# A change to a kernel

A Trainium2 kernel in Tile. Each change is traced through the code before it is run; then its result is given, and at the end why.

## The inputs

From the reference program:

~~~python
D_MODEL = 1024
BATCH = 1
SEQ = 1024
DEPTH = 1
GRID_W = 64
CTX_LEN = 256
N_MIXERS = 3
N_MOD = 6
NORM_EPS = 1e-6
FFN_HIDDEN = ((8 * D_MODEL + 3 * 256 - 1) // (3 * 256)) * 256
S5_GROUP_CH = 16
S5_GROUPS = D_MODEL // S5_GROUP_CH
S5_STATE = 64
SSD_D_INNER = 2 * D_MODEL
SSD_HEADDIM = 64
SSD_HEADS = SSD_D_INNER // SSD_HEADDIM
SSD_GROUPS = 8
SSD_HPG = SSD_HEADS // SSD_GROUPS
SSD_STATE = 128
SSD_CONV = 5
SSD_CHUNK = 128
SSD_BC_DIM = 2 * 2 * SSD_GROUPS * SSD_STATE
SSD_CONV_DIM = SSD_D_INNER + SSD_BC_DIM
SSD_IN_DIM = SSD_D_INNER + SSD_CONV_DIM + 2 * SSD_HEADS
NA_HEADS = 16
NA_HEAD_DIM = D_MODEL // NA_HEADS
NA_ROWS = 8
NA_COLS = 16
N_S5 = (DEPTH + N_MIXERS - 1) // N_MIXERS
N_SSD = (DEPTH + N_MIXERS - 2) // N_MIXERS
N_NA = (DEPTH + N_MIXERS - 3) // N_MIXERS
kernel_name = "hybrid_s5_ssd_natten_prefix_dit"
F32 = jnp.float32
~~~

The reference program's inputs, by name, type and shape:

~~~text
x: float32 [1, 1024, 1024]
c: float32 [1, 1024]
ctx: float32 [1, 256, 1024]
c_ctx: float32 [1024]
ada_w: float32 [1, 1024, 6144]
ada_b: float32 [1, 6144]
norm_mix: float32 [1, 1024]
norm_ffn: float32 [1, 1024]
norm_final: float32 [1024]
ffn_w1: float32 [1, 1024, 2816]
ffn_w3: float32 [1, 1024, 2816]
ffn_w2: float32 [1, 2816, 1024]
s5_lam_re: float32 [1, 2, 64, 64]
s5_lam_im: float32 [1, 2, 64, 64]
s5_log_step: float32 [1, 2, 64]
s5_b_re: float32 [1, 2, 64, 64, 16]
s5_b_im: float32 [1, 2, 64, 64, 16]
s5_c_re: float32 [1, 2, 64, 16, 64]
s5_c_im: float32 [1, 2, 64, 16, 64]
s5_d: float32 [1, 1024]
s5_w_glu: float32 [1, 1024, 1024]
s5_b_glu: float32 [1, 1024]
ssd_w_in: float32 [0, 1024, 8256]
ssd_conv_w: float32 [0, 5, 6144]
ssd_conv_b: float32 [0, 6144]
ssd_dt_bias: float32 [0, 2, 32]
ssd_a_log: float32 [0, 2, 32]
ssd_d: float32 [0, 32]
ssd_norm: float32 [0, 2048]
ssd_w_out: float32 [0, 2048, 1024]
na_w_qkv: float32 [0, 1024, 3072]
na_w_o: float32 [0, 1024, 1024]
na_rpb: float32 [0, 16, 15, 31]
~~~

## The kernel

This version passes the check below. Parts that the changes do not touch are left out, as marked.

~~~python
import math
from contextlib import ExitStack
from itertools import chain
import numpy as np
import concourse.bass as bass
import concourse.tile as tile
from concourse import mybir
F32 = mybir.dt.float32
R32 = mybir.dt.float32r
I32 = mybir.dt.int32
AF = mybir.ActivationFunctionType
OP = mybir.AluOpType
AX = mybir.AxisListType
P = 128
D = 1024
SEQ = 1024
CTX = 256
FH = 2816
NFT = FH // P
T = 8
G = 64
HC = 16
NS = 64
EPS = 1e-6
MAGIC = 12582912.0
HOWS = "YPYP YPYP YEYE YPYE"
ZEN = "VVSVSVSV"
PROG1 = ("A22 G1 B0 A26 A30 C01 O0 C03 q1 A34 K0 A38 A42 C10 A46 A50 K1 L2 C11 O2 C12 C13 A54 A58 T0 T1 T2 T3 G2 F10 K2 R0 P0 Y0 Y1 F11 K3 L3 R1 P1 Y2 Y3 T4 T5 T6 T7 q2 C20 A64 M0 C21 R2 P2 Y4 Y5 C22 M1 R3 P3 Y6 Y7 C23 G3 q3 C30 K4 K5 T8 T9 T10 T11 C31 C32 C33 F30 F31 O6 K6 R4 P4 Y8 Y9 K7 T12 T13 R5 P5 Y10 Y11 T14 T15 w0 l1 M2 m0 w1 R6 S6 R7 S7 X6 Y12 Y13 X7 Y14 Y15")
PROG2 = ("Z0 N0 Z1 Z2 D0 Z3 N1 D1 Z4 H0 H1 N2 D2 Z5 H2 N3 D3 Z6 H3 N4 Z7 D4 H4 I0 J0 N5 D5 I1 J1 H5 W0 W1 N6 D6 I2 J2 H6 I3 J3 W2 W3 x0 x1 x2 x3 N7 D7 I4 J4 H7 V1 b0 w20 w21 l1 I5 J5 g03 g13 I6 J6 g23 g05 g15 I7 J7 V2 g26 x10 x11 x12 x13")
NS1, NS2 = 46, 3
LOG2E = 1.4426950408889634
LN2H = 0.693359375
LN2L = -2.12194440e-4
TWO_PI_1 = 6.28125
TWO_PI_2 = float(np.float32(2 * math.pi - 6.28125))
TWO_PI_3 = 2 * math.pi - 6.28125 - TWO_PI_2
def s5_ffn_kernel(tc, a, out):
    nc = tc.nc
    V, S, E, PE, SY = nc.vector, nc.scalar, nc.gpsimd, nc.tensor, nc.sync
    ctx = ExitStack()
    with ctx:
        ctx.enter_context(tc.manual_schedule())
        sb = ctx.enter_context(tc.tile_pool(name="sb", bufs=1))
        def region(tag, kb, dt=F32):
            return sb.tile([P, int(kb * 256)], dt, tag=tag, name=tag)
        def view(reg, kb, shape, parts=P):
            off = int(round(kb * 256))
            n = int(np.prod(shape))
            v = reg[:parts, off:off + n]
            if len(shape) > 1:
                names = "abcdef"[:len(shape)]
                v = v.rearrange(f"p ({' '.join(names)}) -> p {' '.join(names)}",
                                **{k: d for k, d in zip(names, shape)})
            return v
        ENG = {"S": S, "V": V, "E": E}
        R0 = region("r0", 7)
        RA = region("ra", 80.5)
        RU = region("ru", 40)
        RC = [region(f"c{i}", 16) for i in range(4)]
        RXa, RXc = region("rxa", 8), region("rxc", 8)
        RW = region("rw", 6)
        def bc(ap, axis, n):
            sh = list(ap.shape)
            sh.insert(axis, n)
            return ap.unsqueeze(axis).to_broadcast(sh)
        def tt(o, x, y, op, eng=V):
            eng.tensor_tensor(out=o, in0=x, in1=y, op=op)
        def stt(o, x, s, y, op0, op1, eng=V):
            eng.scalar_tensor_tensor(out=o, in0=x, scalar=s, in1=y, op0=op0, op1=op1)
        def ts(o, x, s1, op0, s2=None, op1=None, eng=V):
            if op1 is None:
                eng.tensor_scalar(out=o, in0=x, scalar1=s1, scalar2=None, op0=op0)
            else:
                eng.tensor_scalar(out=o, in0=x, scalar1=s1, scalar2=s2, op0=op0, op1=op1)
        MUL, ADD, SUB = OP.mult, OP.add, OP.subtract
        pos = [0.0]
        def small(shape, parts=P):
            v = view(R0, pos[0], shape, parts)
            pos[0] += int(np.prod(shape)) / 256
            assert pos[0] <= 7, pos[0]
            return v
        cpk = small([HC + 3 * P + HC + 4 + T + 16 + 8])
        ident, blk, sel = (cpk[:, HC + i * P:HC + (i + 1) * P] for i in range(3))
        o_ = HC + 3 * P
        pat, sgn, msk = cpk[:, o_:o_ + HC], cpk[:, o_ + HC:o_ + HC + 4], cpk[:, o_ + HC + 4:o_ + HC + 12]
        sc2 = cpk[:, o_ + HC + 12:o_ + HC + 28].rearrange("p (k r) -> p k r", r=2)
        dcol = cpk[:, o_ + HC + 28:o_ + HC + 36]
        modb = small([6, T])[:, 0:2]
        nrm = small([2, T])
        S5 = int(round(pos[0] * 256))
        cols = small([2, 2, G])
        LS = small([2, 3, G])
        KD = small([2, 4, 2, HC])[:, 0]
        scs, sc3 = small([8, 2]), small([8, 3])
        rsb, mod2, epsc = small([P + 32]), small([2, T]), small([2])
        mcol = small([4, T])
        ssq, ss2, rt, rtt = small([T, 4]), small([T]), small([T]), small([T])
        frs = small([T])
        STB = 20.125
        STQ = [view(RA, STB * q + 0.125, [160, 2, 16]) for q in range(4)]
        STE = view(RA, 0, [4, 161, 2, 16]).rearrange("p q c r e -> p c q r e")[:, 1:]
        U = view(RU, 0, [G, 160])
        Y = view(RU, 0, [8, T, P])
        CL = [view(r, 0, [2, 2, 8, T, HC]) for r in RC]
        dr = ctx.enter_context(tc.tile_pool(name="dram", bufs=1, space=bass.MemoryType.DRAM))
        psA = tc.tile_pool(name="psA", bufs=1, space=bass.MemoryType.PSUM, reuse_waits="tile")
        pA = psA.__enter__()
        def pool(name):
            p_ = tc.tile_pool(name=name, bufs=1, space=bass.MemoryType.PSUM, reuse_waits="tile")
            return p_, p_.__enter__()
        prow = pA.tile([P, 512], F32, tag="r3", name="prow")
        LTa = pA.tile([P, 512], F32, tag="r0", name="lta")
        LTb = pA.tile([P, 512], F32, tag="r1", name="ltb")
        lbt = pA.tile([P, 512], F32, tag="r4", name="lbt")
        V.memset(prow, 0.0)
        psW, pW = pool("psW")
        NW = [4]
        def pw(shape=(4, P)):
            return pW.tile([P] + list(shape), F32, tag="w", name="pw", bufs=NW[0])
        def pv2():
            return pW.tile([P, 2, 512], F32, tag="v", name="pv", bufs=2)
        lamp = view(RA, 0, [3, G])
        SY.dma_start(lamp, a["lam"])
        X, Xc = U[:, :, 32:160], U[:, :, 0:32]
        xr = a["x"].rearrange("(c s) d -> c s d", s=T)
        for h in range(4):
            SY.dma_start(X[:, 16 * h:16 * h + 16], a["xT"][:, 16 * h:16 * h + 16])
        ctxT = view(RXa, 0, [G, 32])
        SY.dma_start(ctxT, a["ctxT"])
        S.dma_start(cpk, a["cpk"])
        S.dma_start(modb, a["modb"])
        S.dma_start(nrm, a["nrm"])
        BXY = view(RC[0], 0, [2, 2, 2, 16, HC])
        SY.dma_start(BXY[:, 0], a["bxy"][:, 0])
        stage = [[view(r, kb, [2, 512]) for r, kb in ((RC[3], 0), (RC[3], 4), (RC[2], 0), (RC[2], 4), (RC[0], 8), (RC[0], 12),
                                                      (RA, 34), (RA, 38))],
                 [view(RA, 42 + 4 * i, [2, 512]) for i in range(8)]]
        adaw = a["ada_w"]
        def ada1_load(h):
            for k in range(8):
                SY.dma_start(stage[h][k], adaw[k * P:(k + 1) * P, 0:2048].rearrange("p (b n) -> p b n", b=2)[:, :, 512 * h:512 * h + 512])
        ada1_load(0)
        SY.dma_start(BXY[:, 1], a["bxy"][:, 1])
        ada1_load(1)
        def ps_(i):
            return (LTa, lbt)[i // 8][:, G * (i % 8):G * (i % 8) + G]
        def t_(i):
            return view(RA, 0.75 + 0.25 * i, [G])
        V.memset(epsc[:, 0:1], EPS)
        V.memset(epsc[:, 1:2], 1.0)
        S.activation(scs, sc2, AF.Silu)
        V.memset(sc3, 0.0)
        V.tensor_copy(sc3[:, :, 1], scs[:, :, 0])
        junk = [view(RC[1 + 2 * (i // 4)], 4 * (i % 4) + 8 * (i // 4), [2, 512]) for i in range(6)]
        psx, psc = pw([4, P]), pw([16, 32])
        def ada1(h, *ks):
            for k in ks:
                for b in range(2):
                    i = 2 * b + h
                    PE.matmul(prow[32 * i:32 * i + 2], scs[:, k], stage[h][k][:, b], start=k == 0, stop=k == 7, tile_position=(0, 32 * i))
        for i in range(10):
            src = X[:, 8 * i:8 * i + 8] if i < 8 else ctxT[:, 32 * i - 256:32 * i - 224]
            jk, po = junk[i % 6], psx if i < 8 else psc
            S.activation(jk.rearrange("p a b -> p (a b)").rearrange("p (g c) -> p g c", c=src.shape[2]), src, AF.Square)
            tt(jk[:, 0], jk[:, 0], jk[:, 1], ADD, E)
            PE.matmul(po.rearrange("p g c -> p (g c)"), blk, jk[:, 0], start=i % 8 == 0, stop=i in (7, 9))
            if i == 8:
                ada1(0, 0)
        rsx, rsc = rsb[:, 0:P], rsb[:, P:P + 32]
        cid = view(RA, 13.5, [2, P])
        E.tensor_copy(cid.rearrange("p d (j n) -> p d j n", j=2), bc(ident.rearrange("p (d n) -> p d n", d=2), 2, 2))
        lre, lim, lst = lamp[:, 0], lamp[:, 1], lamp[:, 2]
        k2, k1, p1, dt, k4, kp, pp, sp, cs, pr, lrep, limp, r2p, snp, ta_, tb_ = [ps_(i) for i in range(16)]
        k3, r1, pw2, be, al, rp, r2, u2, pw3, sn, q1, q2, tc_, td_ = [t_(i) for i in range(14)]
        E7 = [1 / 5040, 1 / 720, 1 / 120, 1 / 24, 1 / 6, 0.5, 1.0]
        V.tensor_copy(lrep, lre)
# ... lines 177 to 193 left out
        SC = [(-1) ** j / math.factorial(2 * j + 1) for j in range(7)]
        CC = [(-1) ** j / math.factorial(2 * j) for j in range(8)]
# ... lines 196 to 221 left out
        stt(pp, pw3, -1.0, pp, ADD, ADD)
        stt(q1, cs, 1.0, sn, ADD, MUL)
        stt(q2, sn, -2.0, snp, MUL, MUL)
        ts(q1, q1, 2.0, MUL)
        PWF = view(RXa, 0, [T, 2, 2, 32])
        PW = view(RA, 76.5, [8, 2, G])
        CP = view(RA, 5.5, [T, 2, G])
# ... lines 229 to 231 left out
        LQ = [t.rearrange("p (r e) -> p r e", e=G) for t in (LTa[:, 0:192], LTa[:, 192:384])]
        qi = PW[:, 0, 1]
        stt(pr, q2, 1.0, pp, ADD, MUL)
        stt(qi, pp, 1.0, q1, ADD, MUL)
        tt(pr, pr, q2, ADD)
        tt(ta_, qi, limp, MUL)
        ts(PW[:, 0, 0], pr, 1.0, ADD)
# ... lines 239 to 241 left out
        tt(r1, ta_, tc_, ADD)
        tt(q1, tb_, td_, SUB)
        tt(CP[:, 0, 0], r1, k2, MUL)
        tt(CP[:, 0, 1], q1, k2, MUL)
        def cmul(o, x, tmps=(LTa, view(RXc, 0, [256]))):
            m = x.shape[1]
            a_, b_ = (t[:, :128 * m].rearrange("p (m r n) -> p m r n", m=m, r=2) for t in tmps)
            yr, yi = (bc(bc(yb[:, i], 1, 2), 1, m) for i in range(2))
            tt(a_, x, yr, MUL)
            tt(b_, x[:, :, ::-1], yi, MUL)
            tt(o[:, :, 0], a_[:, :, 0], b_[:, :, 0], SUB)
            tt(o[:, :, 1], a_[:, :, 1], b_[:, :, 1], ADD)
        def dup(pt, src):
            for d in range(2):
                sl = slice(64 * d, 64 * d + 64)
                for j in range(2):
                    PE.matmul(pt[64 * j:64 * j + 64, :, sl], ident[:, sl], src(d), start=True, stop=True)
# ... lines 259 to 271 left out
        LB = view(RC[2], 8, [2, T, P])
        def lb_dup(d, i, pt):
            pt = pt.rearrange("p (s g) -> p s g", s=T)
            PE.matmul(pt, cid[:, d], CP[:, :, i] if d else CP[:, ::-1, i], start=True, stop=True)
            S.activation(LB[:, i, :, G * d:G * d + G], pt, AF.Copy, scale=sgn[:, 0:1] if i else 1.0)
# ... lines 277 to 282 left out
        def pw_mul(o, x, y):
            m = x.shape[1]
            a_, b_ = (view(RA, kb, [m, 2, G]) for kb in (42, 43))
            yr, yi = (bc(bc(y[:, i], 1, 2), 1, m) for i in range(2))
            tt(a_, x, yr, MUL, E)
            tt(b_, x[:, :, ::-1], yi, MUL, E)
            tt(o[:, :, 0], a_[:, :, 0], b_[:, :, 0], SUB, E)
            tt(o[:, :, 1], a_[:, :, 1], b_[:, :, 1], ADD, E)
        LH = view(RXc, 0, [2, 3, G])
        SQ = [LS[:, 0], view(RXa, 7.25, [3, G]), LH[:, 0], LH[:, 1], LS[:, 1]]
        def power8():
            pt = pv2()[:, 0, 0:128].rearrange("p (r q d e) -> p r q d e", r=2, q=8, d=2)
            for gp in range(2):
                for d in range(2):
                    sl = slice(64 * d, 64 * d + 64)
                    PE.matmul(pt[64 * gp:64 * gp + 64, :, :, d], ident[:, sl],
                              PW[:, 7].rearrange("p r (q e t) -> p r q e t", q=8, t=2)[:, :, :, :, gp], start=True, stop=True)
            pt = pt.rearrange("p r q d e -> p r (q d e)")
            S.copy(SQ[0][:, 0::2], pt)
            S.activation(SQ[0][:, 1], pt[:, 1], AF.Copy, scale=-1.0)
            S.copy(LQ[0], SQ[0])
# ... lines 304 to 316 left out
        def pw_full(n):
            pt = pv2()[:, 0].rearrange("p (t i d a) -> p t i d a", t=4, i=2, d=2)
            for gp in range(2):
                for d in range(2):
                    PE.matmul(pt[64 * gp:64 * gp + 64, :, :, d], ident[:, 64 * d:64 * d + 64], PW[:, 4 * n:4 * n + 4, :, gp::2],
                              start=True, stop=True)
            S.copy(PWF[:, 4 * n:4 * n + 4], pt)
        PMUL = (1, 3, 5, 6, 8, 10, 13)
        def bd(hb):
            return divmod((0, 2, 1, 3)[hb] if hb < 4 else hb, 2)
# ... lines 327 to 329 left out
        BB = view(RC[3], 8, [2, G, HC])
        def bls(hb):
            return BL1[hb % 5], BL2[hb % 3]
        def bl_make(hb, o2=None):
            if hb >= 16:
                return
            b, d = bd(hb)
            es = slice(64 * d + 8 * b, 64 * d + 8 * b + 8)
            for i in range(2):
                l_ = bc((LBP[hb][:, i] if hb in LBP else LB[:, i, :, es]).rearrange("p s g -> p g s"), 3, HC)
                tt(o2 if i and o2 is not None else bls(hb)[i], bc(BXY[:, b // 2 % 2, i, d, 8 * (b % 2):8 * (b % 2) + 8], 2, T), l_, MUL, E if hb in PMUL else V)
        LBP = {}
        def lb_psum(hb, eng=V):
            n, o = {0: (0, 0), 2: (0, 128), 4: (1, 384), 7: (0, 0), 9: (0, 128), 11: (1, 384), 12: (2, 384), 14: (0, 0),
                    15: (0, 128)}[hb]
            bank = (lbt, LTa, tq)[n]
            b, d = bd(hb)
            LBP[hb] = bank[:, o:o + 128].rearrange("p (i s g) -> p i s g", i=2, s=T)
            src = LB[:, :, :, 64 * d + 8 * b:64 * d + 8 * b + 8]
            if eng is S:
                S.copy(LBP[hb], src)
            else:
                eng.tensor_copy(LBP[hb], src)
        def bl_sum(hb):
            if 4 <= hb < 16:
                E.dma_start(bls(hb)[0], bls(hb)[1], accum_op=ADD)
            elif hb < 4:
                tt(bls(hb)[0], bls(hb)[0], bls(hb)[1], ADD, E)
# ... lines 358 to 372 left out
        def bb_copy(hb):
            b, d = bd(hb)
            S.copy(BB[:, d, 8 * b:8 * b + 8], bls(hb)[0][:, :, 7 if d == 0 else 0])
        r4, mx = view(RA, 74, [4, P]), view(RA, 76, [2, 2, 32])
        def mix_rows():
            S.copy(r4, prow.rearrange("p (m n) -> p m n", m=4))
        def mix_turn():
            for m in range(4):
                PE.transpose(prow[:, P * m:P * m + P], r4[:, m], ident)
        def mix_scale(h):
            hs, pt = slice(4 * h, 4 * h + 4), prow.rearrange("p (m n) -> p m n", m=4)
            for r in range(2):
                tt(cb[:, r, :, hs], pt.rearrange("p m (b j q) -> p b j m q", b=2, j=2)[:, :, h, :, r], modb[:, 0:2, hs], ADD)
            stt(cb[:, :, 1, hs], cb[:, :, 1, hs], 1.0, bc(nrm[:, 0, hs], 1, 2), ADD, MUL)
            for r in range(2):
                tt(mx[:, r].rearrange("p b (j g) -> p b j g", g=T), bc(cb[:, r, :, hs], 3, T), bc(bc(msk, 1, 4), 1, 2), MUL)
        pcol = prow[:, 0:128].rearrange("p (r b g) -> p r b g", r=2, b=2)
        def mix_sel(h):
            PE.matmul(colp[:, :, 32 * h:32 * h + 32], sel, mx[:, 0], start=True, stop=True)
            PE.matmul(pcol, sel, mx, start=True, stop=True)
        def mix_cols(h, eng=V):
            o = cols[:, :, :, 32 * h:32 * h + 32]
            if eng is S:
                S.copy(o, pcol)
            else:
                eng.tensor_copy(o, pcol)
        def u_ctx(b):
            gs = slice(8 * b, 8 * b + 8)
            tt(Xc[:, gs], Xc[:, gs], bc(cols[:, 1, 1, gs], 2, 32), MUL, E)
            tt(Xc[:, gs], Xc[:, gs], bc(cols[:, 1, 0, gs], 2, 32), ADD, E)
        def rs_lat(b):
            if b < 8:
                gs = slice(8 * b, 8 * b + 8)
                tt(X[:, gs], X[:, gs], bc(rsp, 1, 8), MUL)
        def u_act(b, n0, n1):
            for g in range(8 * b + n0, 8 * b + n1):
                S.activation(X[:, g], X[:, g], AF.Identity, bias=cols[:, 0, 0, g:g + 1], scale=cols[:, 0, 1, g:g + 1])
        def u_lat(b, n0=0):
            gs = slice(8 * b + n0, 8 * b + 8)
            tt(X[:, gs], X[:, gs], bc(colp[:, 1, gs], 2, P), MUL)
            tt(X[:, gs], X[:, gs], bc(colp[:, 0, gs], 2, P), ADD)
# ... lines 414 to 421 left out
        def ada_load(m):
            while ada_at[0] < min(64, m):
                i = ada_at[0]
                h, k, b = i // 32, i // 4 % 8, i % 4
                c0 = (2 + b) * D + 512 * h
                SY.dma_start(stg[i], adaw[k * P:(k + 1) * P, c0:c0 + 512])
                ada_at[0] += 1
        def ada(n):
            if ada_at[1] == 0:
                for b in range(4):
                    PE.matmul(pm[32 * b:32 * b + 2], ident[0:8, 2 * b:2 * b + 2], abr, start=True, stop=False, tile_position=(0, 32 * b))
            for i in range(ada_at[1], n):
                while ada_at[0] < 64 and was[ada_at[0]] < i:
                    ada_load(ada_at[0] + 1)
                h, k, b = i // 32, i // 4 % 8, i % 4
                PE.matmul(pm[32 * b:32 * b + 2], sc3[:, k, 1 - h:3 - h], stg[i], start=False, stop=i >= 60, tile_position=(0, 32 * b))
                ada_at[1] += 1
# ... lines 439 to 497 left out
        def rot_ops(dst, src, lq, e0, eng, tmps):
            n, ne = dst.shape[1], dst.shape[3]
            ta, tb = (t[:, :2 * n * ne].rearrange("p (s r e) -> p s r e", r=2, e=ne) for t in tmps)
            return [lambda: tt(ta, src, bc(bc(lq[:, 0, e0:e0 + ne], 1, 2), 1, n), MUL, eng),
                    lambda: tt(tb, src[:, :, ::-1], bc(lq[:, 1:3, e0:e0 + ne], 1, n), MUL, eng),
                    lambda: tt(dst, dst, ta, ADD, eng),
                    lambda: tt(dst, dst, tb, ADD, eng)]
        def rot(*args):
            for op in rot_ops(*args):
                op()
        def rots(*args):
            for a_ in args:
                rot(*a_, V, (LTb, lbt[:, 256:512]))
        ptmp = [view(RW, 4 + i, [256]) for i in range(2)]
        PS = [view(RXc, 3 + 4 * i, [T, 2, 16]) for i in range(2)]
        def pw_sums(i):
            gs = slice(16 * i, 16 * i + 16)
            tt(PS[i], PWF[:, :, 0, :, gs], PWF[:, :, 1, :, gs], ADD, E)
            if i == 0:
                tt(PWF[:, :, 1, :, gs], PWF[:, :, 1, :, gs], PWF[:, :, 0, :, gs], SUB, E)
            else:
                for d, gs, neg in ((slice(0, 2), slice(16, 24), True), (slice(0, 1), slice(24, 32), False), (slice(1, 2), slice(24, 32), True)):
                    re, im = PWF[:, :, 0, d, gs], PWF[:, :, 1, d, gs]
                    tt(im, re if neg else im, im if neg else re, SUB, E)
        def pair(hb, eng):
            b, d = bd(hb)
            e = 8 * (b % 2) + 4 * d
            st = STQ[b // 2][:, :, :, e:e + 4]
            a_ = (st[:, 33:96:2], st[:, 32:95:2], LQ[0] if eng is V else LS[:, 0], 16 * (b // 2) + e)
            if eng is V:
                rots(a_)
            else:
                rot(*a_, E, ptmp)
        def ctx_tree(q, ps, e0=0, e1=16, eng=V):
            st = STQ[q]
            for p in ps:
                w = 2 << p
                lq = SQ[p] if eng is E else LQ[p]
                a_ = (st[:, w - 1:32:w, :, e0:e1], st[:, w // 2 - 1:32:w, :, e0:e1], lq, 16 * q + e0)
                if eng is V:
                    rots(a_)
                else:
                    rot(*a_, E, ptmp)
        def products(ta, tb, src, lq):
            lq = lq.rearrange("p r (q e) -> p q r e", q=4)
            tt(ta, src, bc(lq[:, :, 0], 2, 2), MUL)
            tt(tb, src[:, :, ::-1], lq[:, :, 1:3], MUL)
        def ctx_last():
            ta, tb = (t[:, :128].rearrange("p (q r e) -> p q r e", r=2, q=4) for t in (LTb, tq))
            products(ta, tb, STE[:, 15], LQ[4])
            tt(STE[:, 31], STE[:, 31], ta, ADD)
            tt(STE[:, 31], STE[:, 31], tb, ADD)
        Cs = [view(RXc, kb, [3, 2, 8, HC]) for kb in (0, 4)]
        def cs_load(q, eng=SY):
            eng.dma_start(Cs[q % 2][:, 0:2], a["cxy"][:, q])
        def cs_sign(q):
            c1 = Cs[q % 2][:, 1].rearrange("p d g h -> p (d g h)")
            S.activation(c1, c1, AF.Copy, scale=-1.0)
        def cs_sum(q):
            c0, c1, c2 = (Cs[q % 2][:, i].rearrange("p d g h -> p (d g h)") for i in range(3))
            tt(c2, c0, c1, SUB, E)
        MB = view(RXa, 0, [D])
        def cl_ops(q, d):
# ... lines 561 to 563 left out
            def prod(i, o):
                tt(o, bc(Cs[q % 2][:, (2, 1, 0)[i], d], 2, T), bc(fac[i][:, ::1 - 2 * d].rearrange("p t a -> p a t"), 3, HC), MUL, E)
            def add(o, how, last):
                if how == "P":
                    for h in range(2):
                        hs, pc = slice(4 * h, 4 * h + 4), pw([512])
                        for i, src in enumerate((o, ct)):
                            PE.matmul(pc, ident, src[:, hs].rearrange("p g t h -> p (g t h)"), start=i == 0, stop=i == 1)
                        S.activation(o[:, hs].rearrange("p g t h -> p (g t h)"), pc, AF.Copy, scale=-1.0 if last else 1.0)
                elif how == "Y":
                    E.dma_start(o, ct, accum_op=ADD)
                else:
                    tt(o, o, ct, SUB if last else ADD, E)
            h0, h1 = HOWS.split()[q][2 * d:2 * d + 2]
            return [lambda: prod(0, ct), lambda: prod(1, o0), lambda: add(o0, h0, False), lambda: prod(2, o1), lambda: add(o1, h1, True)]
        PPAIR = (3, 5, 7, 8, 9, 11, 13, 14, 15)
        UACT = {1: (2, 0, 4), 2: (2, 4, 8), 3: (3, 0, 4), 4: (3, 4, 8)}
        UACT.update({5 + i: (4 + i // 2, 4 * (i % 2), 4 * (i % 2) + 4) for i in range(8)})
        UCTX = {1: 2, 3: 3, 6: 4, 7: 5, 9: 6, 11: 7}
        RSL = {0: 2, 1: 3, 3: 4, 5: 5, 6: 6, 8: 7}
        ADA1 = {0: (0, 1), 1: (2, 3, 4), 2: (5, 6, 7)}
        ADA2 = {10: 12, 11: 14, 12: 16, 13: 18, 15: 22}
        BLTR = {0: (), 1: (2, 3), 2: (4,)}
        CTREE = {4: [(0, [0], 0, 8)], 5: [(0, [0], 8, 16)], 6: [(0, [1, 2, 3])],
# ... lines 588 to 592 left out
        CLP = {(0, d): cl_ops(0, d) for d in range(2)}
        CL0 = [CLP[0, d].pop(i) for d, i in ((0, 0), (0, 0), (0, 0), (1, 0), (1, 0), (1, 0))]
        CLAT = {12: 1}
        for hb in range(16):
# ... lines 597 to 614 left out
            if hb == 4:
                mix_cols(1)
                tq = pA.tile([P, 512], F32, tag="r3", name="tq")
# ... lines 618 to 667 left out
        pm = pW.tile([P, 512], F32, tag="m", name="pm")
# ... lines 669 to 675 left out
        ltc = pA.tile([P, 512], F32, tag="r4", name="ltc")
        st1, st2 = (t[:, 384:512].rearrange("p (q r e) -> p q r e", r=2, q=4) for t in (LTb, ltc))
        sf = [LTa[:, 384:448], LTa[:, 448:512]]
        def zeros(t):
            S.copy(t, cpk[:, 0:1].to_broadcast([P, 15 * HC]))
            return t
        kt = zeros(pA.tile([P, 15 * HC], F32, tag="r3", name="kt"))
        KX = [cpk[:, HC + P:HC + P + 15 * HC], cols.rearrange("p a b g -> p (a b g)")[:, 0:15 * HC]]
        KX += [view(RW, 4 + i, [15 * HC]) for i in range(2)]
        KQ = [view(RA, STB * (2 + i // 2) + 2 * (i % 2), [4, P]) for i in range(4)]
        KD_ = [dr.tile([P, 4, 15 * HC], F32, tag=f"kd{q}", name=f"kd{q}") for q in range(4)]
        BBn = [view(r, kb, [2, 2, 16, HC]) for r, kb in ((RC[3], 8), (RXa, 4))]
        def bb_turn(h):
            pts = []
            for ri in range(2):
                pt = pw([2, 16, HC])
                pts.append(pt)
                for gp in range(2):
                    ps = slice(64 * ri, 64 * ri + 64)
                    PE.matmul(pt[64 * gp:64 * gp + 64].rearrange("p d a h -> p (d a) h"), ident[ps, ps],
                              BB[ps, :, 32 * h + gp:32 * h + 32:2].rearrange("p d a h -> p d a h"), start=True, stop=True)
            return pts
        def bb_put(h, pts):
            for ri in range(2):
                S.copy(BBn[h][:, ri], pts[ri])
        def bb(q, d, ri, a_):
            return BBn[q // 2][:, ri, d, 8 * (q % 2) + a_]
# ... lines 703 to 722 left out
        def toeplitz(u):
            q, gi = divmod(u, 4)
            rows = KD_[q][32 * gi:32 * gi + HC]
            n = 15 * HC
            src = bass.AP(rows.tensor, rows.offset, [[HC, T], [n, 4 * HC], [1, P]])
            SY.dma_start(KQ[u % 4], src)
        def fill_ops(q, h, j):
            st = STQ[q][:, :, :, 8 * h:8 * h + 8]
            o = rot_ops(st[:, 32 + 8 * j:39 + 8 * j:2], st[:, 31 + 8 * j:38 + 8 * j:2], LQ[0], 16 * q + 8 * h, V, sf)
            return [o[0], o[2], o[1], o[3]]
        def both_ops(c, e0):
            es, lq = slice(e0, e0 + 8), LQ[0].rearrange("p r (q e) -> p q r e", q=4)
            ta, tb = (t.rearrange("p (q r e) -> p q r e", q=4, r=2) for t in sf)
            src, dst = STE[:, c, :, :, es], STE[:, c + 1, :, :, es]
            return [lambda: tt(ta, src, bc(lq[:, :, 0, es], 2, 2), MUL),
                    lambda: tt(dst, dst, ta, ADD),
                    lambda: tt(tb, src[:, :, ::-1], lq[:, :, 1:3, es], MUL),
                    lambda: tt(dst, dst, tb, ADD)]
        def scan():
            c2 = 95 + NS1
            rest = both_ops(c2 + 1, 0) + both_ops(c2 + 1, 8)
            def one():
                if rest:
                    rest.pop(0)()
            def step(lq, i, o):
                products(st1, st2, STE[:, i], lq)
                tt(STE[:, o], st1, STE[:, o], ADD)
                one()
                tt(STE[:, o], st2, STE[:, o], ADD)
                one()
            for k in range(32):
                step(LQ[1], 31 + 2 * k, 33 + 2 * k)
                if k % 4 == 3:
                    for d in range(2):
                        rest.extend(fill_ops(0, d, k // 4))
            for j in range(8):
                for d in range(2):
                    rest.extend(fill_ops(2, d, j))
            for j in range(1, NS2):
                for e0 in (0, 8):
                    rest.extend(both_ops(c2 + 2 * j + 1, e0))
            for c in range(95, c2):
                step(LQ[0], c, c + 1)
            for c in range(c2, c2 + 2 * NS2, 2):
                step(LQ[1], c, c + 2)
                for e0 in (0, 8):
                    rest.extend(both_ops(c, e0))
            for c in range(c2 + 2 * NS2, 158):
                step(LQ[0], c, c + 1)
            while rest:
                one()
        def fill(q, h, reg, kb):
            tmps = [view(reg, kb + i, [256]) for i in range(2)]
            st, c0 = STQ[q], 32 * h
            for e in (0, 8):
                rot(st[:, 32 + c0:63 + c0:2, :, e:e + 8], st[:, 31 + c0:62 + c0:2, :, e:e + 8], LS[:, 0], 16 * q + e, E, tmps)
        MBd = dr.tile([2, 2, 512], F32, tag="mbd", name="mbd")
        def mod_cols(part):
            r8 = view(RA, 0, [4, P])
            if part == 0:
                S.copy(r8, pm.rearrange("p (j n) -> p j n", j=4))
                for i in range(2):
                    SY.dma_start(MBd[i], r8[96 * i:96 * i + 2].rearrange("p j n -> p (j n)"))
            elif part == 1:
                pt = pw()
                for j in range(4):
                    PE.transpose(pt[:, j], r8[:, j], ident)
                for h in range(2):
                    S.copy(mcol[:, :, 4 * h:4 * h + 4].rearrange("p b j -> p j b"), pt[:, :, h:P:32])
            elif part == 2:
                E.tensor_copy(mod2[:, 0], mcol[:, 1])
                tt(mod2[:, 1], mcol[:, 2], epsc[:, 1:2].to_broadcast([P, T]), ADD, E)
                tt(mod2[:, 1], mod2[:, 1], nrm[:, 1], MUL, E)
        def mod_row(i):
            SY.dma_start(MB, MBd[i:i + 1].rearrange("o h n -> o (h n)").to_broadcast([P, D]))
        def turned(k, half, hs, eng):
            e = 8 * (k % 2) + 4
            c1 = 158 if half else 94
            src = STQ[k // 2][:, c1:c1 - 64:-1, :, e:e + 4]
            if eng is S:
                S.copy(hs, src)
            else:
                eng.tensor_copy(hs, src)
        def flat(t):
            return t.rearrange("p t h -> p (t h)")
        def yview(k, gp):
            return Y[:, k].rearrange("p t (a e h) -> p e a t h", e=2, h=HC)[:, gp]
        def states_mm(k, pts, half, hs, start, stop=True):
            for a_ in range(4):
                for ri in range(2):
                    for d in range(2):
                        cs_ = slice(64 * (half ^ d), 64 * (half ^ d) + 64)
                        c0 = 31 + 64 * half
                        for gp in range(2):
                            ps = slice(64 * gp, 64 * gp + 64)
                            st = hs[ps, :, ri, a_] if d else STQ[k // 2][ps, c0:c0 + 64, ri, 8 * (k % 2) + a_]
                            PE.matmul(flat(pts[gp][cs_, a_]), st, flat(CL[k // 2][ps, ri, d, 4 * (k % 2) + a_]),
                                      start=start and a_ + ri == 0, stop=stop and ri == 1 and a_ == 3)
        def x_mm(k, pool):
            new = not isinstance(pool, list)
            pts = [pool([4, T, HC]) for _ in range(2)] if new else pool
            for a_ in range(4):
                for gp in range(2):
                    g = 2 * a_ + gp
                    kq = KQ[(2 * k + g // 4) % 4][:, g % 4].rearrange("p (t h) -> p t h", t=T)[:, ::-1]
                    PE.matmul(pts[gp][:, a_], U[:, 8 * k + g, 32:160], kq, start=new and a_ == 0, stop=not new and a_ == 3)
            return pts
        scan()
        inner, KO = {}, {}
        HSe = [view(r, kb, [64, 2, 4]) for r, kb in ((RC[3], 14), (RC[3], 12), (RC[3], 14), (RC[3], 12), (RA, 2), (RA, 0), (RA, STB), (RA, STB + 2))]
        HSl = [view(RA, STB * (i // 3) + 4.125 + 2 * (i % 3), [64, 2, 4]) for i in range(6)] + [view(RA, 2 * i, [64, 2, 4]) for i in range(2)]
        def run(prog):
            for w in prog.split():
                op, i = w[0], int(w[1:])
                if op == "A":
                    ada(i)
                elif op == "O":
                    KO[i] = [zeros(pw([15 * HC])) if i == 6 else kt, zeros(pw([15 * HC]))]
                elif op == "M":
                    mod_cols(i)
                elif op == "K":
                    k_mats(*divmod(i, 2), KO.get(i) or [kt, zeros(pw([15 * HC])) if i < 4 else pm[:, 0:15 * HC]])
                elif op == "L":
                    cs_load(i, S)
                elif op == "G":
                    cs_sign(i)
                elif op == "q":
                    cs_sum(i)
                    if i == 2:
                        pw_sums(1)
                elif op == "B":
                    bb_put(1, bb_turn(1))
                    bb_put(0, bb_turn(0))
                elif op == "C":
                    q, part = divmod(i, 10)
                    if (q, part // 2) not in CLP:
                        CLP[q, part // 2] = cl_ops(q, part // 2)
                    fs = CLP[q, part // 2]
                    for _ in range(len(fs) if part % 2 else 3):
                        fs.pop(0)()
                elif op == "F":
                    fill(*divmod(i, 10), *((RW, 0) if i >= 30 else (RC[3], 12)))
                elif op == "T":
                    toeplitz(i)
                elif op == "R":
                    turned(i, 0, HSe[i], S)
                elif op == "Z":
                    turned(i, 1, HSl[i], ENG[ZEN[i]])
                elif op == "P":
                    if i in (4, 5):
                        inner[i] = [pw([4, T, HC]) for _ in range(2)]
                        states_mm(i, inner[i], 0, HSe[i], True, False)
                        x_mm(i, inner[i])
                    else:
                        inner[i] = x_mm(i, pw)
                        states_mm(i, inner[i], 0, HSe[i], False)
                elif op == "S":
                    inner[i] = [pw([4, T, HC]), pw([4, T, HC]) if i == 6 else pm.rearrange("p (a t h) -> p a t h", a=4, t=T)]
                    states_mm(i, inner[i], 0, HSe[i], True, False)
                elif op == "X":
                    x_mm(i, inner[i])
                elif op == "Y":
                    S.copy(yview(i // 2, i % 2), inner[i // 2][i % 2])
                elif op == "N":
                    late[i] = [pe8([4, T, HC]) for _ in range(2)]
                    states_mm(i, late[i], 1, HSl[i], True)
                elif op == "D":
                    for gp, po in enumerate(late[i]):
                        tt(yview(i, gp), po, yview(i, gp), ADD)
                elif op == "H":
                    S.activation(Y[:, i], Y[:, i], AF.Gelu_apprx_tanh)
                elif op == "I":
                    if GH[0] is None:
                        GH[0] = tuple(view(region(t, 16, R32), 0, [4, 8, P]) for t in ("c1", "c0"))
                    late[i] = gt_hi(i, 0)
                elif op == "J":
                    gt_lo(i, 0, late[i])
                elif op == "W":
                    if not W0:
                        W0.append(region("c2", 16, R32))
                        late["wh"] = view(W0[0], 0, [8, 512])
                    E.tensor_copy(view(W0[0], 4 * i, [1024]), wr0[i])
                elif op == "w":
                    cq, h = divmod(i, 10)
                    SY.dma_start(wr0[h], a["w_glu"][cq // 2][:, 1024 * h:1024 * h + 1024])
                elif op == "b":
                    SY.dma_start(bglu, a["b_glu"].to_broadcast([P, D]))
                elif op == "l":
                    load_glu()
                elif op == "m":
                    mod_row(0)
                elif op == "x":
                    gate(i % 10, slice(4 * (i // 10), 4 * (i // 10) + 4))
                elif op == "V" and i == 2:
                    for j in range(4):
                        v = slice(1024 * j, 1024 * j + 1024)
                        split(wr0[j], (WR[1][0][:, v], WR[1][1][:, v]), E)
                elif op == "V":
                    GR.append(region("ra", 80.5, R32))
                    GH[1] = (view(GR[0], 16, [4, 8, P]), view(GR[0], 32, [4, 8, P]))
                    WR.append((view(W0[0], 0, [8 * 512]), view(GR[0], 0, [8 * 512])))
                    WR.append((view(GR[0], 48, [8 * 512]), view(GR[0], 64, [8 * 512])))
                    for j in range(4):
                        v = slice(1024 * j, 1024 * j + 1024)
                        tt(WR[0][1][:, v], wr0[j], WR[0][0][:, v].bitcast(F32), SUB, (E, V)[j // 2])
                elif op == "g":
                    glu_h(i // 10, i % 10 + 1)
        late, W0, WR, PZ, GH, GR, LG = {}, [], [], {}, [None, None], [], []
        bglu = view(RU, 32, [D])
        wraw = view(RXc, 0, [2048])
        wr0 = [view(RXa, 4, [1024]), view(RW, 0, [1024]), wraw[:, 0:1024], wraw[:, 1024:2048]]
        def load_glu():
            n = len(LG)
            LG.append(n)
            SY.dma_start(wraw, a["w_glu"][n][:, 2048:4096])
        def pe8(shape, tag="e", bufs=8):
            return pE.tile([P] + list(shape), F32, tag=tag, name="pe", bufs=bufs)
        def gt_hi(k, half, eng=S):
            pt = pe8([4, P])
            for i in range(4):
                PE.transpose(pt[:, i], Y[:, k, 4 * half + i], ident)
            if eng is S:
                S.copy(GH[half][0][:, :, k], pt)
            else:
                eng.tensor_copy(GH[half][0][:, :, k], pt)
            return pt
        def gt_lo(k, half, pt):
            h_, l_ = GH[half]
            tt(l_[:, :, k], pt, h_[:, :, k].bitcast(F32), SUB)
        def gt(k, half):
            gt_lo(k, half, gt_hi(k, half))
        def split(raw, hl, eng=V, ceng=S):
            if ceng is S:
                S.copy(hl[0], raw)
            else:
                ceng.tensor_copy(hl[0], raw)
            tt(hl[1], raw, hl[0].bitcast(F32), SUB, eng)
        def gh_(s):
            h_, l_ = GH[s // 4]
            return h_[:, s % 4], l_[:, s % 4]
        def gate(s, ks):
            y = Y[:, ks, s]
            n = y.shape[2] if len(y.shape) == 4 else 0
            g = MB.rearrange("p (k n) -> p k n", n=P)[:, ks]
            tt(y, y, bc(g, 2, n) if n else g, MUL, E)
        def glu_h(s, n):
            wH = late["wh"]
            h_, l_ = gh_(s)
            if s not in PZ:
                PZ[s] = [pe8([512]), 0]
            pz, n0 = PZ[s]
            for k in range(n0, n):
                PE.matmul(pz, h_[:, k], wH[:, k], start=k == 0, stop=False)
                PE.matmul(pz, l_[:, k], wH[:, k], start=False, stop=False)
            PZ[s][1] = max(n, n0)
        def glu_mm(cq, s):
            wH, wL = (w.rearrange("p (k n) -> p k n", k=8) for w in WR[cq])
            h_, l_ = gh_(s)
            if cq == 0 and s < 4:
                glu_h(s, 8)
                pz = PZ[s][0]
                for k in range(8):
                    PE.matmul(pz, h_[:, k], wL[:, k], start=False, stop=k == 7)
                return pz
            pz = pe8([512])
            for k in range(8):
                PE.matmul(pz, h_[:, k], wH[:, k], start=k == 0, stop=False)
                PE.matmul(pz, h_[:, k], wL[:, k], start=False, stop=False)
                PE.matmul(pz, l_[:, k], wH[:, k], start=False, stop=k == 7)
            return pz
        run(PROG1)
        psW.__exit__(None, None, None)
        psA.__exit__(None, None, None)
        psE = tc.tile_pool(name="psE", bufs=1, space=bass.MemoryType.PSUM, reuse_waits="tile")
        pE = psE.__enter__()
        for _ in range(4):
            pe8([512])
        run(PROG2)
        W0, GR = W0[0], GR[0]
        X1 = region("c3", 16)
        xs = [view(X1, 4 * i, [D]) for i in range(4)]
        for s in range(4):
            SY.dma_start(xs[s], xr[:, s])
        TT = [[view(GR, kb + 8 * j, [4, 4, P]) for j in range(2)] for kb in (0, 48, 64)]
        def glu_unit(cq, s, *others):
            def step():
                for g in others:
                    next(g, None)
            cs_ = slice(cq * 512, cq * 512 + 512)
            pz = glu_mm(cq, s)
            step()
            tt(pz, pz, bglu[:, cs_], ADD)
            S.activation(pz, pz, AF.Sigmoid)
            step()
            y = Y[:, 4 * cq:4 * cq + 4, s]
# ... lines 1018 to 1023 left out
        def gt_steps(k):
            pt = gt_hi(k, 1)
            yield
            yield
            yield
            gt_lo(k, 1, pt)
        def rsqrt(o, x, t):
            ts(x, x, 1.0 / D, MUL, EPS, ADD)
            ts(o.bitcast(I32), x.bitcast(I32), 1, OP.logical_shift_right, 0x7fffffff, OP.bitwise_xor)
            ts(o, o, 0.68 * 2.0 ** -65, MUL)
            for _ in range(3):
                tt(t, o, o, MUL)
                stt(t, t, -0.5, x, MUL, MUL)
                stt(o, t, 1.5, o, ADD, MUL)
        def rms_steps(s0, s1):
            sl = slice(s0, s1)
            yield
            V.tensor_reduce(ss2[:, sl], ssq[:, sl, 0:2], AX.X, ADD)
            rsqrt(rt[:, sl], ss2[:, sl], rtt[:, sl])
            yield
        def h2s(s, tbs, kk, eng=V):
            if eng is V:
                ts(tbs[kk], Y[:, 4 * kk:4 * kk + 4, s], rt[:, s:s + 1], MUL)
            else:
                tt(tbs[kk], Y[:, 4 * kk:4 * kk + 4, s], bc(rt[:, s:s + 1].to_broadcast([P, P]), 1, 4), MUL, eng)
        def h2s_steps(s, tbs, n):
            for _ in range(n):
                yield
            h2s(s, tbs, 0, E)
            h2s(s, tbs, 1, E)
# ... lines 1054 to 1071 left out
        def together(*gens):
            gens = list(gens)
            while gens:
                for g in list(gens):
                    if next(g, g) is g:
                        gens.remove(g)
        def raw13(ft, a0=0, a1=4):
            SY.dma_start(wraw[:, 512 * a0:512 * a1], a["w13"][ft].rearrange("p w k n -> p (w k n)")[:, 512 * a0:512 * a1])
# ... lines 1080 to 1092 left out
        NPL = 2
        CNT = (((0, 0, 0, 0), (2, 2, 2, 0)), ((3, 3, 3, 3), (3, 2, 2, 0)))
        raw = wraw.rearrange("p (a n) -> p a n", a=4)
        ring = [[view(W0, 4 * i + 2 * j, [4, P]) for j in range(2)] for i in range(4)]
        OP_ = {}
        def t_split(o, x, eng):
            S.copy(o[0], x)
            tt(o[1], x, o[0].bitcast(F32), SUB, eng)
        def op_split(ft, j, x, eng=E):
            o = ring[(4 * min(ft, NPL) + 7 * max(ft - NPL, 0) + j) % 4]
            OP_[ft, j] = o
            t_split([t.rearrange("p k n -> p (k n)") for t in o], x, eng)
        RMS = {0: (0, 4), 4: (4, 6), 6: (6, 7)}
# ... lines 1106 to 1121 left out
        psF = tc.tile_pool(name="psF", bufs=1, space=bass.MemoryType.PSUM, reuse_waits="tile")
        pF = psF.__enter__()
        NPU = [2]
        def pf(shape):
            return pF.tile([P] + list(shape), F32, tag="dn", name="pd", bufs=4)
        def pu_():
            return pF.tile([P, 512], F32, tag="u", name="pu", bufs=NPU[0])
        def pt_():
            return pF.tile([P, 512], F32, tag="t", name="pt", bufs=2)
        w2r = [view(RU, 32, [D]), view(RW, 0, [D])]
        tmp = [view(r, kb + 2 * i, [512]) for r, kb in ((RU, 36), (RXa, 4)) for i in range(2)]
        G2 = region("c3", 16, R32)
        GB = [[view(g, kb + 4 * i, [D]) for i in range(4)] for g, kb in ((G2, 0), (GR, 0))]
        def gb(ft):
            return GB[ft == NFT - 1]
        def raw2(ft):
            SY.dma_start(w2r[ft % 2], a["w2"][ft * P:(ft + 1) * P])
        def gate2(ft, eng=V):
            tt(w2r[ft % 2], w2r[ft % 2], MB, MUL, eng)
        def load2(ft):
            gate2(ft)
            split(w2r[ft % 2], gb(ft)[2:], E)
        def mm3(pu, wh, wl, bh, bl, start, stop):
            PE.matmul(pu, wh, bh, start=start, stop=False)
            PE.matmul(pu, wh, bl, start=False, stop=False)
            PE.matmul(pu, wl, bh, start=False, stop=stop)
        def mm4(pu, w, b, start, stop):
            for k in range(4):
                mm3(pu, w[0][:, k], w[1][:, k], b[0][:, :, k], b[1][:, :, k], start and k == 0, stop and k == 3)
        def gate_up(ft, n, t):
            ns = slice(512 * n, 512 * n + 512)
            gh, gl = gb(ft)[:2]
            S.copy(gh[:, ns], t)
            tt(gl[:, ns], t, gh[:, ns].bitcast(F32), SUB)
# ... lines 1156 to 1174 left out
        def bb_(i, j):
            return [t[:, :, 4 * i:4 * i + 4] for t in GH[j]]
        BV = [bb_(0, 0), bb_(1, 0), TT[0], TT[1], TT[2], bb_(1, 1), bb_(0, 1)]
        s5 = R0[:, S5:S5 + 512]
        def hl(x, s):
            return [t[:, s].rearrange("p k n -> p (k n)") for t in x]
        tf = [tmp[2], tmp[3], s5, R0[:, 0:512], R0[:, 1028:1540]]
        def f32s(x):
            return [t.bitcast(F32) for t in x]
        tq_, TSRC = [], [x for s in range(4) for x in ([(6, s)] if s < 2 else []) + [(0, s), (1, s)]]
        def t_next():
            while len(tq_) < 2 and TSRC:
                j, s = TSRC.pop(0)
                tq_.append(pt_())
                S.copy(tq_[-1], f32s(hl(BV[j], s))[0])
            return tq_.pop(0)
        def t3_steps(s, t, eng):
            b12, b22 = (f32s(hl(x, s)) for x in (BV[6], BV[5]))
            a_ = t
            if eng is V:
                a_ = t_next()
            tt(a_, b22[0], b12[0] if a_ is t else a_, SUB, eng)
            yield
            tt(a_, a_, b22[1], ADD, eng)
            yield
            tt(t, a_, b12[1], SUB, eng)
            t_split(hl(BV[3], s), t, E)
            yield
# ... lines 1203 to 1217 left out
        def t1_copy(s):
            if s < 4 and len(T1A) == s:
                T1A.append(pt_() if XT is None else XT[s // 2][:, s % 2])
                S.copy(T1A[s], f32s(hl(BV[6], s))[0])
# ... lines 1222 to 1236 left out
        def prep(ft):
            tt(s5, raw[:, 2], raw[:, 3], ADD, E)
            tt(raw[:, 2], raw[:, 0], raw[:, 2], SUB, E)
            tt(raw[:, 0], s5, raw[:, 0], SUB, E)
            yield
            op_split(ft, 2, raw[:, 0])
            yield
            op_split(ft, 3, raw[:, 2])
            yield
            tt(raw[:, 1], raw[:, 1], raw[:, 0], SUB, E)
            raw13(ft + 1, 0, 1)
            yield
        def pd_(i):
            return ([XT[0][:, 0], XT[1][:, 0]] + UT[1:])[i % 5] if XT is not None else pu_() if i % 3 == 2 else pf([512])
        XT = None
# ... lines 1252 to 1281 left out
        def fin_rms(s):
            r = frs[:, s:s + 1]
            tt(r, ssq[:, s, 0:1], ssq[:, s, 1:2], ADD)
            S.activation(r, r, AF.Sqrt, bias=epsc[:, 0:1], scale=1.0 / D)
        def fin_out(s, n):
            r, ks = frs[:, s:s + 1], slice(4 * n, 4 * n + 4)
            o = Y[:, ks, s]
            if n:
                V.reciprocal(r, r)
                stt(o, o, r, NFb[:, ks], MUL, MUL)
            else:
                o = xn[s % 4]
                S.activation(o, o, AF.Copy, scale=r)
            SY.dma_start(out.rearrange("(c s) (k n) -> c s k n", s=T, n=P)[:, s, ks], o)
# ... lines 1296 to 1317 left out
        psF = tc.tile_pool(name="psG", bufs=1, space=bass.MemoryType.PSUM, reuse_waits="tile")
        pF = psF.__enter__()
        XT = [pF.tile([P, 2, 512], F32, tag=f"x{i}", name=f"xt{i}") for i in range(2)]
        UT = [pF.tile([P, 512], F32, tag=f"u{i}", name=f"ut{i}") for i in range(4)]
        RG = [ring[i] for i in range(4)]
        GS = [[view(G2, 4 * i + 2 * j, [512]) for j in range(2)] for i in range(4)]
        rA, rB, rC = R0[:, 0:512], R0[:, 1028:1540], view(RW, 4, [512])
        t0, t1, t2, t3 = tmp
        WB = [[w[:, 512 * n:512 * n + 512] for n in range(2)] for w in w2r]
        def w2_op(i):
            (b11, b12), (b21, b22) = WB
            return {1: b11, 7: b12, 2: b21, 6: b12, 3: b22, 5: b11, 4: b21}[i]
        PAIRS = range(NPL, NFT - 2, 2)
        seq = []
        for f in list(PAIRS) + [NFT - 2]:
            U = [("U", f, j) for j in range(7)]
            if f == NPL:
                seq += U
            else:
                M = {j: ("D", f - 2, j) for j in range(2, 7)}
                seq += U[:3] + [M[6], M[2], M[5], M[3], U[3], M[4]] + U[4:]
            if f in PAIRS:
                U = [("U", f + 1, j) for j in range(7)]
# ... lines 1341 to 1378 left out
        UN = [sum(x[0] == "U" for x in seq[:i]) for i in range(len(seq))]
        def u_bank(i):
            return UT[UN[i] % 4]
        def u_mm(i):
            kind, ft, j = seq[i]
            mm4(u_bank(i), RG[i % 4], BV[j], True, True)
        def d_banks(i, j):
            if j in (2, 3):
                return [((UN[i] + s) % 4, UT[(UN[i] + s) % 4]) for s in range(4)]
            return [(s, XT[s // 2][:, s % 2]) for s in range(4)]
        def d_mm(i):
            kind, ft, j = seq[i]
            wh, wl = (t.rearrange("p k n -> p (k n)") for t in RG[i % 4])
            gh, gl = GS[{1: 0, 7: 1, 2: 0, 6: 1, 3: 2, 5: 3, 4: 0}[j]]
            for s, pd in d_banks(i, j):
                cs_ = slice(s * P, s * P + P)
                for n, (w, b) in enumerate(((gh, wh), (gh, wl), (gl, wh))):
                    PE.matmul(pd, w[:, cs_], b, start=j in (1, 2, 4) and n == 0, stop=n == 2,
                              skip_group_check=j not in (1, 2, 4))
        def d_adds(i, j):
            k0, s0, op = {1: (0, 0, ADD), 7: (4, 0, SUB), 6: (0, 4, ADD), 5: (4, 4, ADD), 2: (0, 0, ADD), 3: (4, 0, SUB),
                          4: (0, 4, ADD)}[j]
            if j in (2, 3):
                for s, pd in d_banks(i, j):
                    y = Y[:, k0:k0 + 4, s0 + s]
                    tt(y, y, pd.rearrange("p (k n) -> p k n", k=4), op)
            else:
                for h in range(2):
                    y = quad(k0, s0, h)
                    tt(y, y, XT[h].rearrange("p s (k n) -> p s k n", k=4), op)
        def quad(k0, s0, h):
            return Y[:, k0:k0 + 4, s0 + 2 * h:s0 + 2 * h + 2].rearrange("p k s n -> p s k n")
        def to_diff(k, h, op=SUB):
            tt(quad(4, 0, h), quad(4, 0, h), quad(k, k, h), op)
        def hi(o, x):
            S.copy(o[0], x)
        def lo(o, x, eng=V):
            tt(o[1], x, o[0].bitcast(F32), SUB, eng)
# ... lines 1417 to 1458 left out
        def after_u(ft, j):
            if not (ft > NPL and ft <= NFT - 2 and ft % 2 == 0):
                return
            if j == 0:
                tt(rB, rB, t3, ADD)
                hi(GS[3], rB)
            elif j == 1:
                lo(GS[2], rC)
            elif j == 2:
                lo(GS[3], rB)
        def post_d(i, j):
            d_adds(i, j)
            if j == 1:
                lo(GS[1], rA)
            elif j == 2:
                hi(GS[0], t3)
            elif j == 3:
                lo(GS[0], t3)
        def t1_go():
            for _ in range(3):
                next(rest, None)
        DIFF = {(NPL, 5): (0, 0), (NPL + 1, 0): (0, 1), (NPL + 1, 3): (4, 0), (NPL + 1, 5): (4, 1),
                (NFT - 2, 4): (0, 0, ADD), (NFT - 2, 5): (0, 1, ADD), (NFT - 1, 1): (4, 0, ADD), (NFT - 1, 4): (4, 1, ADD)}
        LAST = {(NFT - 1, 1): (0, 0), (NFT - 1, 2): (0, 1), (NFT - 1, 3): (1, 0), (NFT - 1, 4): (1, 1)}
        u_mm(0)
        def gates():
            for ft in range(NPL, NPL + 2):
                for _ in range(4):
                    yield
                gate2(ft, E)
# ... lines 1489 to 1513 left out
_SHAPE = (1, SEQ, D)
def layouts(i):
# ... lines 1516 to 1520 left out
    pat = np.tile(np.eye(HC, dtype=np.float32), (8, 1))
# ... lines 1522 to 1524 left out
    sel = np.tile(np.eye(HC, dtype=np.float32), (8, 8))
# ... lines 1526 to 1552 left out
def kernel(**inputs):
# ... lines 1554 to 1557 left out
    for name, v in layouts(inputs).items():
        arrays[f"in_{name}"] = v
        aps[name] = nc.dram_tensor(f"in_{name}", v.shape, mybir.dt.from_np(v.dtype), kind="ExternalInput").ap()
    out = nc.dram_tensor("out_0", (SEQ, D), F32, kind="ExternalOutput").ap()
# ... lines 1562 to 1566 left out
~~~

## The check

Each version is built for the chip and then run in the instruction-level simulator with its race detector on. The run must end, and the outputs must be finite and agree with the reference within bounds. A version can fail by a data race, a semaphore race, a deadlock, NaN or inf, wrong values, a read of memory that it has not written, or a refusal by the build. The simulator fills memory that was never written with NaN and refuses most reads of bytes that still belong to an earlier tile. Tile gives a tile its slot at its first write; tiles of one tag take their slots in the order in which the code first writes them, while other ready work may be reordered; a deadlock over slots is found when the kernel is built.

## Change 1, to the kernel above

~~~diff
--- before.py
+++ after.py
@@ -23,9 +23,9 @@
 NS = 64
 EPS = 1e-6
 MAGIC = 12582912.0
-HOWS = "YPYP YPYP YEYE YPYE"
+HOWS = "YPYP EPEP YEYE YPYE"
 ZEN = "VVSVSVSV"
-PROG1 = ("A22 G1 B0 A26 A30 C01 O0 C03 q1 A34 K0 A38 A42 C10 A46 A50 K1 L2 C11 O2 C12 C13 A54 A58 T0 T1 T2 T3 G2 F10 K2 R0 P0 Y0 Y1 F11 K3 L3 R1 P1 Y2 Y3 T4 T5 T6 T7 q2 C20 A64 M0 C21 R2 P2 Y4 Y5 C22 M1 R3 P3 Y6 Y7 C23 G3 q3 C30 K4 K5 T8 T9 T10 T11 C31 C32 C33 F30 F31 O6 K6 R4 P4 Y8 Y9 K7 T12 T13 R5 P5 Y10 Y11 T14 T15 w0 l1 M2 m0 w1 R6 S6 R7 S7 X6 Y12 Y13 X7 Y14 Y15")
+PROG1 = ("A22 G1 B0 A26 A30 C01 O0 C03 q1 A34 K0 A38 A42 C10 C11 K1 L2 A46 A50 O2 C12 C13 A54 A58 T0 T1 T2 T3 F10 F11 G2 R0 K2 K3 L3 P0 Y0 Y1 A64 M0 R1 T4 T5 P1 Y2 Y3 q2 C20 T6 T7 C21 R2 P2 Y4 Y5 C22 M1 R3 P3 Y6 Y7 C23 G3 q3 C30 K4 K5 T8 T9 T10 T11 C31 C32 C33 F30 F31 R4 P4 Y8 Y9 O6 K6 K7 T12 T13 R5 P5 Y10 Y11 T14 T15 w0 l1 M2 m0 w1 R6 S6 R7 S7 X6 Y12 Y13 X7 Y14 Y15")
 PROG2 = ("Z0 N0 Z1 Z2 D0 Z3 N1 D1 Z4 H0 H1 N2 D2 Z5 H2 N3 D3 Z6 H3 N4 Z7 D4 H4 I0 J0 N5 D5 I1 J1 H5 W0 W1 N6 D6 I2 J2 H6 I3 J3 W2 W3 x0 x1 x2 x3 N7 D7 I4 J4 H7 V1 b0 w20 w21 l1 I5 J5 g03 g13 I6 J6 g23 g05 g15 I7 J7 V2 g26 x10 x11 x12 x13")
 NS1, NS2 = 46, 3
 LOG2E = 1.4426950408889634
@@ -869,7 +869,7 @@
                 elif op == "Z":
                     turned(i, 1, HSl[i], ENG[ZEN[i]])
                 elif op == "P":
-                    if i in (4, 5):
+                    if i in (0, 4, 5):
                         inner[i] = [pw([4, T, HC]) for _ in range(2)]
                         states_mm(i, inner[i], 0, HSe[i], True, False)
                         x_mm(i, inner[i])
~~~

### Trace

1. Hunks in order.
 - HOWS, group q=1: "YPYP" becomes "EPEP". `add` for h0 becomes a GpSimd `tt(o, o, ct, ADD, E)` instead of `E.dma_start(o, ct, accum_op=ADD)`, for d=0 and d=1.
 - PROG1: C11 goes ahead of K1; A46 A50 go behind C11, K1, L2; F10 F11 go ahead of G2; R0 goes ahead of K2; K2 K3 L3 go ahead of P0; A64 M0 go behind Y1, ahead of R1; T4 T5 sit ahead of P1, T6 T7 behind C20; R4 P4 Y8 Y9 go ahead of O6 K6 K7.
 - "P" with i=0 takes the branch with `states_mm` first and `x_mm` second on two "w" tiles.

2. HOWS. With q=1, `[2*d:2*d+2]` gives "EP" twice. The first add has last=False, so ADD in both forms; the second stays "P" with scale -1.0. `o` is in CL[1] and `ct` was the SBUF source of a DMA as well as the target of GpSimd `prod`, so the GpSimd operands are legal. Each Q7 core reads its own 16 partitions here. The addresses of `ct` are in left-out lines. Values are unchanged.

3. P0. Are all PSUM bits started? `states_mm(0, ..., True, False)` sets start at a_=0, ri=0 for d=0 (partitions 0–63) and d=1 (64–127), on both pts. All four quadrants are cleared before any accumulation, since a_=0, ri=0 is the first pair of matmuls per tile. Columns of a_=1..3 find clear bits and overwrite. Then `new = not isinstance(pool, list)` is False, so `x_mm` has start=False and stop at a_=3, accumulating on bits already set. That is the Trainium skill's PSUM rule for `first_mm` once per bank and quadrant. Sum order alone changes.

4. KQ slots (u % 4). T0..T3 fill KQ[0..3] after K0, K1. P0 reads KQ[0], KQ[1]; T4, T5 overwrite them after P0. P1 reads KQ[2], KQ[3]; T6, T7 come after P1. P2 reads T4/T5 data and P3 reads T6/T7 data. KD_[1] comes from K2, K3, both ahead of T4. At the end, P4 reads T8, T9, and T12, T13 still follow P4 as well as K6, K7; T14 follows P5. Closed.

5. RC[3]. Fill temporaries for F10, F11 are 12–14 KB; HSe[0] is 14–16 KB. R0 now waits through K2 K3 L3 before P0: L3 writes RXc, and the printed KX views are cpk, cols and RW 4–6. BBn[0] is 8–12. HSe[1] at 12–14 is written by R1 after F11 and read by P1; C20 follows. No printed write hits HSe[0] in between. Closed as far as k_mats shows.

6. Cs. L2 writes Cs[0] after C03 and K1; G2 then q2 follow it. L3 writes Cs[1]; C10..C13 are all earlier and G3, q3 later. K2, K3 run after C13, so CL[1] is complete. K6, K7 run after C33. Closed.

7. M0. r8 is RA 0–2 KB, chunks 0 to 14 of STQ[0]. P0, P1 and R1 read chunks from 31 on (`c0 = 31 + 64 * half`, `94:30:-1`). HSe[4] is RA 2–4, and HSe[5] at RA 0 is written by R5, after M1 has read r8. A64 precedes M0 so pm is complete; K4 reuses pm later. Closed.

8. "w" slots, initially `NW = [4]`. O0 holds one, and C03's P adds take two briefly. C11 now takes its two before K1's tile, and K0 has consumed O0's. O2 holds one across C13's two short tiles until K2, as three tiles in all. K3 takes one, then P0 two, freed by Y0, Y1. P4's two are freed by Y8, Y9 before O6 takes two for K6; K7 takes pm. Never more than three held, and each release precedes the next need in code order. No slot cycle.

9. Do A46, A50 still read intact `stg[42..49]`? They now follow C11, which writes the second output of CL[1], d=0, and K1 and L2. The views `stg` and the list `was` are in left-out lines, so whether any lies in RC[1] cannot be formed. C10 already wrote RC[1] before A46, and C12, C13 before A54, which only narrows the question; it stays open. A64 moving earlier only shortens the life of stg 58..63 against C20. Loads inside `ada` follow their earlier user in code order, so no queue cycle arises.

10. Weighing. Every printed access keeps its producer ahead of its reader. The riskiest visible one is P0's new accumulation, closed by `start=start and a_ + ri == 0` covering both partition halves. The remaining risk is wrong values through stg 42..49 against C11. The forecast is a pass.

Verdict before the run: it passes the check (chance of passing: 77 in 100).

### Result

The version passed the check. It also gave the right result on a Trainium2 chip.

## Why change 1 passed

A near version produced NaN or inf:

~~~text
NonfiniteError: kd3_1253 has 32768 nan elements, 50%
~~~

From that version to this one:

~~~diff
--- before.py
+++ after.py
@@ -26,5 +26,5 @@
 HOWS = "YPYP EPEP YEYE YPYE"
 ZEN = "VVSVSVSV"
-PROG1 = ("A22 G1 B0 A26 A30 C01 O0 C03 q1 A34 K0 A38 A42 C10 C11 K1 L2 A46 A50 O2 C12 C13 A54 A58 T0 T1 T2 T3 F10 F11 G2 R0 K2 P0 Y0 Y1 A64 M0 K3 L3 R1 P1 Y2 Y3 q2 C20 T4 T5 T6 T7 C21 R2 P2 Y4 Y5 C22 M1 R3 P3 Y6 Y7 C23 G3 q3 C30 K4 K5 T8 T9 T10 T11 C31 C32 C33 F30 F31 R4 P4 Y8 Y9 O6 K6 T12 T13 R5 P5 Y10 Y11 K7 T14 T15 w0 l1 M2 m0 w1 R6 S6 R7 S7 X6 Y12 Y13 X7 Y14 Y15")
+PROG1 = ("A22 G1 B0 A26 A30 C01 O0 C03 q1 A34 K0 A38 A42 C10 C11 K1 L2 A46 A50 O2 C12 C13 A54 A58 T0 T1 T2 T3 F10 F11 G2 R0 K2 K3 L3 P0 Y0 Y1 A64 M0 R1 T4 T5 P1 Y2 Y3 q2 C20 T6 T7 C21 R2 P2 Y4 Y5 C22 M1 R3 P3 Y6 Y7 C23 G3 q3 C30 K4 K5 T8 T9 T10 T11 C31 C32 C33 F30 F31 R4 P4 Y8 Y9 O6 K6 K7 T12 T13 R5 P5 Y10 Y11 T14 T15 w0 l1 M2 m0 w1 R6 S6 R7 S7 X6 Y12 Y13 X7 Y14 Y15")
 PROG2 = ("Z0 N0 Z1 Z2 D0 Z3 N1 D1 Z4 H0 H1 N2 D2 Z5 H2 N3 D3 Z6 H3 N4 Z7 D4 H4 I0 J0 N5 D5 I1 J1 H5 W0 W1 N6 D6 I2 J2 H6 I3 J3 W2 W3 x0 x1 x2 x3 N7 D7 I4 J4 H7 V1 b0 w20 w21 l1 I5 J5 g03 g13 I6 J6 g23 g05 g15 I7 J7 V2 g26 x10 x11 x12 x13")
 NS1, NS2 = 46, 3
~~~

The break that the near version shows is a Toeplitz load that runs before both K steps of its group have filled the DRAM tile. `toeplitz(u)` uses `divmod(u, 4)`, so T12 and T13 read `KD_[3]`. K6 and K7 call `k_mats` with (3, 0) and (3, 1).

The access pattern `[[HC, T], [n, 4 * HC], [1, P]]` names 8 × 64 × 128 = 65536 elements. The near version runs `K6 T12 T13 R5 P5 Y10 Y11 K7`, and its message gives 32768 NaN in kd3, exactly 50% of one such read. T12 is likely the reader. So K6 alone leaves half of the read range unwritten; how `k_mats` divides it is not printed, and the count is the evidence.

This version has `K6 K7 T12 T13`. The rule comes from the code and the check: Tile orders a read behind writes that the code has already issued, and cannot wait for a later one, so the NaN fill is read. K2 and K3 likewise both precede T4.

P0's new order also holds: `start=start and a_ + ri == 0` clears both partition halves, then `x_mm` accumulates without a start, as the Trainium skill's PSUM page requires. On a chip the near version would read whatever that part of the DRAM tile held before K7 wrote it; no chip run of it is shown.

The trace in hindsight. Step 4 decided it: "T12, T13 still follow P4 as well as K6, K7", and K2 and K3 "both ahead of T4". The near version broke the first of these, since K7 came after T12 and T13; its K2 and K3 still preceded T4. The trace gave the order only as a passing remark beside the KQ slots and ranked P0's accumulation as the riskiest access.

Step 9 left open whether `stg` 42 to 49 survive C11; the pass shows no harm in the simulator, and the right chip result agrees. Step 8's slot count rested partly on `k_mats`, left out; the successful build settles that no slot cycle exists. Steps 2 and 5 also leaned on left-out `cl_ops` and `k_mats`.

To carry over. When a schedule string is reordered, check for each load from a DRAM scratch tile that every step writing part of its range, here both K steps of the group, comes earlier in the string.
